# A change to a kernel

A Trainium2 kernel in raw Bass. Each change is traced through the code before it is run; then its result is given, and at the end why.

## The inputs

From the reference program:

~~~python
D_MODEL = 1024
BATCH = 1
SEQ = 256
DEPTH = 2
DEC_BATCH = 8
DEC_SEQ = 1
PAST_LEN = 2048
PAGE_SIZE = 128
SSD_HEADS = 16
SSD_HEAD_DIM = 64
SSD_INNER = SSD_HEADS * SSD_HEAD_DIM
SSD_GROUPS = 2
SSD_STATE = 128
SSD_CONV_DIM = SSD_INNER + 2 * SSD_GROUPS * SSD_STATE
CONV_WIDTH = 4
CHUNK = 128
LRU_HEADS = 16
LRU_BLOCK = 64
LRU_WIDTH = LRU_HEADS * LRU_BLOCK
LRU_C = 8.0
MIX_WIDTH = SSD_INNER + LRU_WIDTH
IN_WIDTH = SSD_INNER + SSD_CONV_DIM + SSD_HEADS + 2 * LRU_WIDTH
D_FF = 2816
N_EXPERTS = 8
TOP_K = 2
D_FF_EXPERT = 3584
N_DENSE = (DEPTH + 1) // 2
N_MOE = DEPTH // 2
EPS = 1e-6
kernel_name = "hymba_ssd_rglru_moe_step"
~~~

The reference program's inputs, by name, type and shape:

~~~text
x_prompt: float32 [1, 256, 1024]
x_sample: float32 [8, 1, 1024]
state_ssd: float32 [2, 8, 16, 64, 128]
state_ssd_conv: float32 [2, 8, 3, 1536]
state_lru: float32 [2, 8, 1024]
state_lru_conv: float32 [2, 8, 3, 1024]
ln_mix: float32 [2, 1024]
w_in: float32 [2, 1024, 4624]
ssd_conv_w: float32 [2, 4, 1536]
ssd_conv_b: float32 [2, 1536]
ssd_dt_bias: float32 [2, 16]
ssd_A_log: float32 [2, 16]
ssd_D: float32 [2, 16]
ssd_norm: float32 [2, 1024]
lru_conv_w: float32 [2, 4, 1024]
lru_conv_b: float32 [2, 1024]
lru_w_a: float32 [2, 16, 64, 64]
lru_b_a: float32 [2, 1024]
lru_w_x: float32 [2, 16, 64, 64]
lru_b_x: float32 [2, 1024]
lru_lambda: float32 [2, 1024]
lru_norm: float32 [2, 1024]
w_out: float32 [2, 2048, 1024]
ln_ffn: float32 [2, 1024]
ffn_w_gate: float32 [1, 1024, 2816]
ffn_w_up: float32 [1, 1024, 2816]
ffn_w_down: float32 [1, 2816, 1024]
moe_w_router: float32 [1, 1024, 8]
moe_w_gate: float32 [1, 8, 1024, 3584]
moe_w_up: float32 [1, 8, 1024, 3584]
moe_w_down: float32 [1, 8, 3584, 1024]
ln_final: float32 [1024]
~~~

## The kernel

This version passes the check below. Parts that the changes do not touch are left out, as marked.

~~~python
from contextlib import ExitStack
import concourse.bass as bass
from concourse import mybir
P = 128
F32 = mybir.dt.float32
F32R = mybir.dt.float32r
I32 = mybir.dt.int32
ALU = mybir.AluOpType
ACT = mybir.ActivationFunctionType
AX = mybir.AxisListType
LAYERS = 2
D = 1024
KD = D // P
TP, NB = 256, 8
T = TP + NB
Q = 128
NC = TP // Q
HEADS, HD, GROUPS, NS = 16, 64, 2, 128
CW = 4
XBC = 1536 // P
XT = 1024 // P
# ... lines 22 to 37 left out
SP, PE, ACTE, DVE = (mybir.EngineType.SP, mybir.EngineType.PE, mybir.EngineType.Activation, mybir.EngineType.DVE)
PASSES = 3
JOBS = NE * PASSES
PA = dict(ln_mix=0, conv_w=8, conv_b=56, ssd_norm=68, lru_norm=76, ln_ffn=84, b_a=92, b_x=100, lam=108)
# ... lines 42 to 45 left out
class BankPlan:
    def __init__(self):
        self.count = [0] * 8
        self.where = {}
    def add(self, bank, *name):
        assert name not in self.where, name
        self.where[name] = (bank, self.count[bank])
        self.count[bank] += 1
BA, BB, BN, Q0, Q1, Q2, Q3, Q4 = range(8)
SCAL_TILE = 4
XL_FIRST = 3
LRU_GATES_AT = 2
LRU_EXP_AT = 3
LRU_MULT_AT = 7
SAM_AT_Z = {-1: 0, 1: 1, 3: 2, 5: 3, 7: 4}
SAM_AT_GATE = {1: 5, 3: 6, 4: 7}
DECAY_AT_Z = {0: 0, 2: 1, 4: 2, 6: 3, 8: 4}
# ... lines 63 to 68 stand in the diff
    def tile(*name):
        pl.add((BA, BB)[tiles[0] % 2], *name)
        tiles[0] += 1
    samples = [0] * LAYERS
    def sample(l):
        pl.add((BN, Q0)[samples[l] % 2], "sam", l, samples[l])
        samples[l] += 1
    for m in range(KD):
        tile("x", m)
    for i in range(4):
        pl.add(Q0 + i, "par", i)
    for l in range(LAYERS):
        pl.add(BN, "ln_mix", l)
# ... lines 82 to 84 left out
        for m in range(XT):
            tile("xl", l, m)
            if m == SCAL_TILE:
                pl.add(Q0, "scal", l)
        for c in range(NC):
            for h in range(2):
                pl.add(Q1 + 2 * c + h, "xtok", l, c, h)
        pl.add(BN, "btok", l)
        pl.add(Q0, "cb", l)
        for c in range(NC):
            for g in range(GROUPS):
                pl.add(Q1 + 2 * c + g, "state", l, c, g)
        for i in range(5):
            pl.add((Q1, Q2, Q3, Q4, BN)[i], "rows", l, i)
        for i in range(2):
            pl.add((BN, Q0)[i], "final", l, i)
        sample(l)
        for g in range(GROUPS):
            tile("inter", l, g)
        for m in range(XT):
            tile("z", l, m)
            pl.add(Q1 + m % 4, "cum", l, m)
# ... lines 107 to 111 left out
                    tile("gx", l, mt)
        for m in range(XT):
            tile("gate", l, m)
            if m in SAM_AT_GATE:
                sample(l)
            if m == INTRA_AT:
# ... lines 118 to 130 stand in the diff
        if l == 0:
            for m in range(FT):
                tile("fg", m)
                tile("fu", m)
            for m in range(KD):
                tile("fd", m)
    pl.add(Q0, "logits")
    for t in range(3):
        for h in range(2):
            pl.add(Q1 + (2 * t + h) % 4, "hntok", t, h)
            pl.add((BA, BB)[(tiles[0] + h) % 2], "xtokf", t, h)
    pl.add(Q0, "rank")
    for i in range(2):
        pl.add(Q3 + i, "gather", i)
    return pl, tiles[0]
PLAN, TILES = plan_fills()
def dense_units():
    units = []
    def proj(kind, w, l, col, m_tiles, k_parts, last):
        for m in range(0, m_tiles, 2):
            for k0, kn in k_parts:
                units.append((w, l, k0, kn, col + m * P, last(m + 1)))
    for l in range(LAYERS):
# ... lines 154 to 160 stand in the diff
                units.append(("ffn_w_up", 0, 0, KD, m * P, ("fu", m + 1)))
            proj("fd", "ffn_w_down", 0, 0, KD, [(0, 8), (8, 8), (16, 6)], lambda m: ("fd", m))
    return units
UNITS = dense_units()
def expert_stream():
    out = []
# ... lines 167 to 178 left out
def trunk(nc, a, o):
    with ExitStack() as ctx:
        def sb(name, shape, dt=F32):
            return ctx.enter_context(nc.sbuf_tensor(name, shape, dt))
        def sem(name):
            return ctx.enter_context(nc.semaphore(name))
# ... lines 185 to 187 left out
        mean_d = sb("mean_d", [P, P])
        mean_g = sb("mean_g", [P, P])
        causal = sb("causal", [P, P])
        before = sb("before", [P, P])
# ... lines 192 to 194 left out
        sam_bc = sb("sam_bc", [P, 2, 4 * P])
        eps = sb("eps", [P, 1])
        scratch1 = sb("scratch1", [P, 1])
        w_router = sb("w_router", [P, KD, NE])
# ... lines 199 to 206 left out
        rs = sb("rs", [P, 3, T])
# ... lines 208 to 217 left out
        ypart = sb("ypart", [P, XT, NB, 8])
        ysam = sb("ysam", [P, XT, NB])
# ... lines 220 to 222 left out
        arena = mixer_ctx.enter_context(nc.sbuf_tensor("arena", [P, 27200], F32))
# ... lines 224 to 242 left out
        seg = carve(HEADS, NC, Q)
        xc = carve(XBC, T)
# ... lines 245 to 247 left out
        ig = carve(XT, T)
# ... lines 249 to 252 left out
        ysz = carve(XT, T)
# ... lines 254 to 258 left out
        ygl = carve(XT, T)
        dtx = carve(NC, HEADS, HD)
        hrow = arena[:, at[0] - NC * HEADS * HD:at[0] - NC * HEADS * HD + XT * P]
# ... lines 262 to 264 left out
        ytok = carve(NC, HEADS, HD)
        r_at = at[0]
        rg = carve(XT, T)
# ... lines 268 to 271 left out
        th = carve(XT, T)
# ... lines 273 to 276 left out
        states = carve(2, XT, NS)
        htf = carve(HEADS * HD)
        prod = htf.rearrange("p (m n) -> p m n", n=NS)
# ... lines 280 to 358 left out
        mult_arg = sem("mult_arg")
        mult_ready = sem("mult_ready")
        h_ready = sem("h_ready")
        sdecay_ready = sem("sdecay_ready")
        st_new = sem("st_new")
# ... lines 364 to 369 stand in the diff
        mix_ready = sem("mix_ready")
        final_out = sem("final_out")
        rows_out = sem("rows_out")
        hrows_out = sem("hrows_out")
        copies_out = sem("copies_out")
# ... lines 375 to 378 left out
        z_ready = sem("z_ready")
        yssd_ready = sem("yssd_ready")
        ylru_ready = sem("ylru_ready")
# ... lines 382 to 409 left out
        w_view = {k: a[k].rearrange("l (k p) n -> l p k n", p=P)
                  for k in ("w_in", "w_out", "ffn_w_gate", "ffn_w_up", "ffn_w_down")}
# ... lines 412 to 414 left out
        def col(l, table, name, i=0):
            base = 0 if table is PA else PA_ROWS
            c = base + table[name] + i
            return par[:, l, c:c + 1]
# ... lines 419 to 423 left out
            return par[:, l, c0:c0 + 192].rearrange("p (b k m) -> p k m b", b=NB, k=3)[:, k]
        moe0 = PLAN.count
        G_BANK, U_BANK, T_BANK, S_BANK = BA, BB, BN, Q0
        Y_BANKS, X_BANKS = (Q1, Q2), (Q3, Q4)
        block = ctx.enter_context(nc.Block())
# ... lines 429 to 434 stand in the diff
            eng.dma_start(x_in[0:NB, 2, :], a["x_sample"].rearrange("b a d -> (b a) d")).then_inc(x_landed, 16)
            np_loads = 0
            def rows(view, tile, r0, n):
                nonlocal np_loads
                eng.dma_start(par_in[r0:r0 + n, tile, :], view).then_inc(par_landed, 16)
                np_loads += 1
            for l in range(LAYERS):
                one = lambda name: a[name][l].rearrange("(m p) -> m p", p=P)
                for name, src in (("ln_mix", "ln_mix"), ("conv_b", "ssd_conv_b"), ("ssd_norm", "ssd_norm"),
                                  ("lru_norm", "lru_norm"), ("ln_ffn", "ln_ffn"), ("b_a", "lru_b_a"),
                                  ("b_x", "lru_b_x"), ("lam", "lru_lambda")):
                    v = one(src)
                    rows(v, 7 * l, PA[name], v.shape[0])
                rows(a["ssd_conv_w"][l].rearrange("k (m p) -> (k m) p", p=P), 7 * l, PA["conv_w"], CW * XBC)
# ... lines 449 to 459 left out
        def _(sp):
            for i, (w, l, k0, kn, c, last) in enumerate(UNITS):
# ... lines 462 to 465 left out
                dst = wring[:, s, 0:kn * 256].rearrange("p (k n) -> p k n", k=kn)
                sp.dma_start(dst, w_view[w][l, :, k0:k0 + kn, c:c + 256]).then_inc(w_landed[s], 16)
            def load(slot, view, e, k0, kn, c, cn):
                dst = wring[:, slot, :].rearrange("p (k n) -> p k n", k=kn)
                src = view[bass.ds(e, 1), :, k0:k0 + kn, c:c + cn].rearrange("a p k n -> p (a k) n")
                sp.dma_start(dst, src).then_inc(w_landed[slot], 16)
# ... lines 472 to 494 left out
        def _(pool):
            for dst, name in ((dt_bias, "ssd_dt_bias"), (a_neg, "ssd_A_log"), (d_skip, "ssd_D")):
                pool.dma_start(dst[:, :], a[name].rearrange("l h -> h l"), allow_slow_non_contiguous=True).then_inc(heads_landed, 16)
# ... lines 498 to 505 left out
            for dst, src, op, fill_with, base, pattern, mult in (
# ... lines 507 to 511 left out
                nc.gpsimd.affine_select(out=dst, in_=src, compare_op=op, fill=fill_with, base=base,
                                        pattern=pattern, channel_multiplier=mult).then_inc(consts_ready, 1)
            nc.gpsimd.memset(mean_d[:, :], 1.0 / D).then_inc(consts_ready, 1)
# ... lines 515 to 519 left out
            def load_states(l, b):
                pool.dma_start(states[:, b % 2, :, :], st_view(a["state_ssd"], l, b)
                               ).then_inc(st_landed[b % 2], 16)
            for l in range(LAYERS):
# ... lines 524 to 544 left out
                pool.dma_start(conv_p[l, 0], crow[0:3, :]).then_inc(rows_out, 16)
                pool.dma_start(conv_s[l, :, 2, :], crow[3:11, :]).then_inc(rows_out, 16)
                pool.dma_start(lconv_p[l, 0], lrow[0:3, :]).then_inc(rows_out, 16)
                pool.dma_start(lconv_s[l, :, 2, :], lrow[3:11, :]).then_inc(rows_out, 16)
                for i in range(2):
                    b, n = fill("final", l, i)
# ... lines 551 to 574 stand in the diff
                for i in range(2):
                    b, n = fill("hrows", l, i)
                    pool.wait_ge(evac[b], n + 1)
                pool.dma_start(lru_p[l], hrow[0:1, :]).then_inc(hrows_out, 16)
                pool.dma_start(lru_s[l], hrow[1:9, :]).then_inc(hrows_out, 16)
            pool.wait_ge(hrows_out, LAYERS * 32)
# ... lines 581 to 598 left out
        def _(pe):
            def begin(*name):
                b, n = fill(*name)
                if n:
                    pe.wait_ge(evac[b], n)
                return bank[b]
            def done(ins, *name):
                ins.then_inc(full[fill(*name)[0]], 1)
            def evacuated(*name):
                b, n = fill(*name)
                pe.wait_ge(evac[b], n + 1)
            def mm(out, lhsT, rhs, start=True, stop=True):
                return nc.tensor.matmul(out, lhsT, rhs, start=start, stop=stop)
            def flip(out, in_):
                k = in_.shape[0]
                return nc.tensor.transpose(out, in_, ident[0:k, 0:k])
            def unit_landed(i):
                s = slot_of_unit(i)
                before_it = sum(slot_of_unit(x) == s for x in range(i))
# ... lines 618 to 639 left out
            def mean_square(name, weight, squares, ready):
                out = begin(*name)
                for i, s in enumerate(squares):
                    ready(i)
                    ins = mm(out[:, 0:T], weight, s, start=i == 0, stop=i == len(squares) - 1)
                done(ins, *name)
# ... lines 646 to 660 left out
            for l in range(LAYERS):
# ... lines 662 to 713 left out
                for i in range(5):
                    out = begin("rows", l, i)
                    src = raw if i < 3 else xlraw
                    for q in range(4):
                        m = 4 * i + q if i < 3 else 4 * (i - 3) + q
                        ins = flip(out[0:11, q * P:(q + 1) * P], src[:, m, TP:TP + 11])
                    done(ins, "rows", l, i)
                for i in range(2):
                    out = begin("final", l, i)
                    evacuated("state", l, 1, i)
                    for q in range(4):
                        ins = flip(out[:, q * P:(q + 1) * P], htf[:, (4 * i + q) * P:(4 * i + q + 1) * P])
                    done(ins, "final", l, i)
                spread_sample(l, 0)
                for g in range(GROUPS):
                    out = begin("inter", l, g)
                    evacuated("state", l, 0, g)
                    done(mm(out[:, :], xc[:, XT + 2 + g, Q:2 * Q], ht0[:, 512 * g:512 * g + 512]), "inter", l, g)
                for m in range(XT):
                    project(("z", l, m), l, m, "z", lambda k: hn[:, k], KD)
                    out = begin("cum", l, m)
                    for i in range(2):
                        h = 2 * m + i
                        ins = mm(out[:, i * TP:(i + 1) * TP], ident[0:HEADS, h:h + 1].to_broadcast([HEADS, P]),
                                 dts[:, CUM, 0:TP])
                    done(ins, "cum", l, m)
                    if m in SAM_AT_Z:
                        spread_sample(l, SAM_AT_Z[m])
                    if m == LRU_GATES_AT:
                        pe.wait_ge(conv_ready, 22 * l + 22)
                        pe.wait_ge(gatew_landed, 64 * (l + 1))
                        for mt in range(XT):
                            for i, kind in enumerate(("ga", "gx")):
                                out = begin(kind, l, mt)
                                done(mm(out[:, 0:T], gate_w[:, i, mt, :], xlc[:, mt, :]), kind, l, mt)
                for m in range(XT):
                    project(("gate", l, m), l, m, "gate", lambda k: hn[:, k], KD)
                    if m in SAM_AT_GATE:
                        spread_sample(l, SAM_AT_GATE[m])
                    if m == INTRA_AT:
                        for c in range(NC):
                            for g in range(GROUPS):
                                out = begin("intra", l, c, g)
                                pe.wait_ge(seg_done, 8 * l + 4 * g + 4)
                                for i in range(8):
# ... lines 759 to 787 stand in the diff
                if l == 0:
                    for m in range(FT):
                        project(("fg", m), 0, m, "fg", lambda k: hn[:, k], KD, normed(m == 0, 8))
                        project(("fu", m), 0, m, "fu", lambda k: hn[:, k], KD)
                    for m in range(KD):
                        project(("fd", m), 0, m, "fd", lambda k: hid[:, k], FT,
                                (lambda k: evacuated("fu", k)) if m == 0 else None)
            out = begin("logits")
            pe.wait_ge(hn_ready, 32)
            pe.wait_ge(heads_landed, 64)
            for t in range(3):
                n = P if t < 2 else NB
                for k in range(KD):
                    ins = mm(out[0:n, t * NE:(t + 1) * NE], hn[:, k, t * P:t * P + n], w_router[:, k, :],
                             start=k == 0, stop=k == KD - 1)
            done(ins, "logits")
            for t in range(3):
                n = P if t < 2 else NB
                for h in range(2):
                    for kind, src in (("hntok", hn), ("xtokf", xT)):
                        out = begin(kind, t, h)
                        for i in range(4):
                            ins = flip(out[0:n, i * P:(i + 1) * P], src[:, 4 * h + i, t * P:t * P + n])
                        done(ins, kind, t, h)
            out = begin("rank")
# ... lines 813 to 818 left out
            done(ins, "rank")
# ... lines 820 to 872 left out
            def job(j):
                for s in range(STEPS):
# ... lines 875 to 884 left out
                    if s > 0:
                        down(s - 1, j, STREAM.index(("d", s - 1, 0)), n - 1)
# ... lines 887 to 889 left out
                def ready(i):
# ... lines 891 to 893 left out
                gather(ready, lambda ins, i: ins.then_inc(full[X_BANKS[i]], 1))
                pe.wait_ge(selg_ready, j + 1)
                pe.wait_ge(evac[S_BANK], moe0[S_BANK] + j * SCATTERS + 6)
                for t in range(3):
                    n = P if t < 2 else NB
                    ins = flip(bank[S_BANK][:, t * P:t * P + n], sel_g[0:n, t, :])
                ins.then_inc(full[S_BANK], 1)
                down(STEPS - 1, j, STREAM.index(("d", STEPS - 1, 0)), j * STEPS + STEPS - 1)
# ... lines 902 to 915 left out
        def _(act):
            def filled(*name):
                b, n = fill(*name)
                act.wait_ge(full[b], n + 1)
                return bank[b]
            def evacd(ins, *name):
                ins.then_inc(evac[fill(*name)[0]], 1)
            def evacuated(*name):
                b, n = fill(*name)
                act.wait_ge(evac[b], n + 1)
            def f(out, in_, fn=ACT.Copy, **kw):
                return nc.scalar.activation(out, in_, fn, **kw)
            def rms(name, i):
                out = filled(*name)
# ... lines 930 to 936 stand in the diff
                    v = states[:, b % 2, mt, :]
                    ins = f(v, v, scale=hexp[:, mt, b:b + 1])
                ins.then_inc(sdecay_ready, 1)
            load_inputs(act)
            act.wait_ge(consts_ready, 8)
            for m in range(KD):
                evacuated("x", m)
                f(sq[:, m], xT[:, m], ACT.Square).then_inc(sq_ready, 1)
            for l in range(LAYERS):
                rms(("ln_mix", l), 0)
# ... lines 947 to 953 left out
                for m in range(XBC + 1):
                    if m < XBC:
                        evacd(f(raw[:, m, 3:], filled("xbc", l, m)[:, 0:T]), "xbc", l, m)
                    if m > 0:
                        act.wait_ge(conv_ready, 22 * l + m)
                        f(xc[:, m - 1, 0:TP], xc[:, m - 1, 0:TP], ACT.Silu).then_inc(xc_ready, 1)
                act.wait_ge(conv_ready, 22 * l + 13)
                f(xc[:, :, TP:T], xc[:, :, TP:T], ACT.Silu).then_inc(xc_ready, 1)
# ... lines 962 to 965 left out
                for m in range(XL_FIRST):
                    evacd(f(xlraw[:, m, 3:], filled("xl", l, m)[:, 0:T]), "xl", l, m)
                act.wait_ge(dt_ready, l + 1)
                for c in range(NC):
                    f(dts[:, DEC, c * Q:(c + 1) * Q], dts[:, CUM, c * Q:(c + 1) * Q], ACT.Exp, scale=-1.0,
                      bias=dts[:, CUM, (c + 1) * Q - 1:(c + 1) * Q])
                f(sdt[:, 0:NB], dts[:, DTA, TP:T], ACT.Exp)
                f(dts[:, 3, 0:1], dts[:, CUM, TP - 1:TP], ACT.Exp).then_inc(dec_ready, 1)
                for m in range(XL_FIRST, XT):
                    evacd(f(xlraw[:, m, 3:], filled("xl", l, m)[:, 0:T]), "xl", l, m)
                evacuated("scal", l)
                f(ecum[:, :], tok[:, 4, :], ACT.Exp).then_inc(ecum_ready, 1)
                evacd(f(btok.rearrange("p c g n -> p (c g n)"), filled("btok", l)[:, :]), "btok", l)
                for g in range(GROUPS):
                    evacd(f(ht0[:, 512 * g:512 * g + 512], filled("state", l, 0, g)[:, :]), "state", l, 0, g)
                for i in range(5):
                    out = filled("rows", l, i)
                    dst = crow[0:11, 512 * i:512 * i + 512] if i < 3 else lrow[0:11, 512 * (i - 3):512 * (i - 3) + 512]
                    evacd(f(dst, out[0:11, :]), "rows", l, i)
                for i in range(2):
                    evacd(f(stf[:, 4 * i:4 * i + 4, :].rearrange("p m n -> p (m n)"), filled("final", l, i)[:, :]),
                          "final", l, i)
                for m in range(XT + 1):
                    if m < XT:
                        evacd(f(ysz[:, m, :], filled("z", l, m)[:, 0:T]), "z", l, m)
                    if m > 0:
                        evacuated("cum", l, m - 1)
                        f(seg[:, 2 * m - 2:2 * m], seg[:, 2 * m - 2:2 * m], ACT.Exp).then_inc(segexp_ready, 1)
                    if m in DECAY_AT_Z:
                        start_sample(l, DECAY_AT_Z[m])
                    if m == LRU_GATES_AT:
                        act.wait_ge(rows_out, 64 * (l + 1))
                        act.wait_ge(final_out, 16 * (l + 1))
                        for mt in range(XT):
                            evacd(f(rg[:, mt, :], filled("ga", l, mt)[:, 0:T], ACT.Sigmoid, bias=col(l, PA, "b_a", mt)),
                                  "ga", l, mt)
                            evacd(f(ig[:, mt, :], filled("gx", l, mt)[:, 0:T], ACT.Sigmoid, bias=col(l, PA, "b_x", mt)),
                                  "gx", l, mt)
                        for i in range(2):
                            evacuated(("ga", "gx")[i], l, XT - 1)
                    if 0 <= m - LRU_EXP_AT < XT // 2:
                        pair = (2 * (m - LRU_EXP_AT), 2 * (m - LRU_EXP_AT) + 1)
                        for mt in pair:
# ... lines 1009 to 1014 stand in the diff
                        start_sample(l, DECAY_AT_GATE[m])
                    if m == INTRA_AT:
                        act.wait_ge(mult_arg, l + 1)
                        f(th[:, :, :], th[:, :, :], ACT.Sqrt).then_inc(mult_ready, 1)
# ... lines 1019 to 1037 stand in the diff
                rms(("ln_ffn", l), 0)
                if l == 0:
                    for m in range(FT):
                        evacd(f(silu_t[:, m % 2, :], filled("fg", m)[:, 0:T], ACT.Silu), "fg", m)
                    for m in range(KD):
                        evacuated("fd", m)
                        f(sq[:, m], xT[:, m], ACT.Square).then_inc(sq_ready, 1)
            def high_part(i):
                return f(xg_hi[:, i], bank[X_BANKS[i]][:, :]).then_inc(xg_hi_ready, 1)
            for t in range(3):
                n = P if t < 2 else NB
                for h in range(2):
                    evacd(f(acc[0:n, t, 512 * h:512 * h + 512], filled("xtokf", t, h)[0:n, :]), "xtokf", t, h)
# ... lines 1051 to 1055 left out
            def used(j, p):
# ... lines 1057 to 1062 left out
                elif mat == "d":
# ... lines 1064 to 1073 left out
            def job(j, first_split=0):
                for p in range(PER_JOB + SPLITS):
# ... lines 1076 to 1084 left out
                    if (mat, h) == ("g", 1):
# ... lines 1086 to 1088 left out
                        f(act_g[:, s % 2, :], bank[G_BANK][:, :], ACT.Silu).then_inc(evac[G_BANK], 1)
# ... lines 1090 to 1112 left out
            for t in range(3):
                n = P if t < 2 else NB
                act.wait_ge(acc_done, 2 * t + 2)
                f(square_t[0:n, :], acc[0:n, t, :], ACT.Square, accum_out=ssum[0:n, t:t + 1]).then_inc(act_step, 1)
# ... lines 1117 to 1120 left out
        def _(dve):
            steps = [0]
            V = nc.vector
            def link(ins):
                steps[0] += 1
                ins.then_inc(dve_step, 1)
                dve.wait_ge(dve_step, steps[0])
            def filled(*name):
                b, n = fill(*name)
                dve.wait_ge(full[b], n + 1)
                return bank[b]
            def evacd(ins, *name):
                ins.then_inc(evac[fill(*name)[0]], 1)
            def evacuated(*name):
                b, n = fill(*name)
                dve.wait_ge(evac[b], n + 1)
            def stt(out, in0, scalar, in1, op0=ALU.mult, op1=ALU.add):
                return V.scalar_tensor_tensor(out=out, in0=in0, scalar=scalar, in1=in1, op0=op0, op1=op1)
            def tt(out, in0, in1, op):
                return V.tensor_tensor(out, in0, in1, op)
            def over(ap, *shape):
                return ap.unsqueeze(len(ap.shape)).broadcast_to(list(ap.shape) + list(shape))
            def softplus_tail(u, w, lw):
                link(V.tensor_scalar(w, w, -1.0, TINY, ALU.add, ALU.add))
                link(V.reciprocal(w, w))
                link(stt(lw, lw, TINY, w, ALU.add, ALU.mult))
# ... lines 1147 to 1149 left out
            for m in range(KD):
                evacd(V.tensor_copy(xT[:, m, :], filled("x", m)[:, 0:T]), "x", m)
            for g in range(4):
                out = filled("par", g)
                for i in range(4 * g, min(4 * g + 4, 14)):
                    l, r = i // 7, par_rows(i)
                    c0 = sum(par_rows(x) for x in range(i % 7))
                    ins = V.tensor_copy(par[:, l, c0:c0 + r], out[:, (i % 4) * P:(i % 4) * P + r])
                evacd(ins, "par", g)
                evacuated("par", g)
            def normed(name, l, gain):
                evacuated(*name)
                link(V.reciprocal(rs[:, 0, :], rs[:, 0, :]))
                for k in range(KD):
                    stt(hn[:, k, :], xT[:, k, :], col(l, PA, gain, k), rs[:, 0, :], ALU.mult, ALU.mult
                        ).then_inc(hn_ready, 1)
            def conv(l, src, dst, table, w, b, tiles, m):
                link(V.tensor_scalar(dst[:, m, 0:TP], src[:, m, 0:TP], col(l, table, w, m), col(l, table, b, m),
                                     ALU.mult, ALU.add))
                for k in range(1, CW):
                    ins = stt(dst[:, m, 0:TP], src[:, m, k:k + TP], col(l, table, w, k * tiles + m), dst[:, m, 0:TP])
# ... lines 1171 to 1173 left out
            def conv_sample(l, src, dst, table, w, b, tiles, state):
                c0 = (0 if table is PA else PA_ROWS)
                cols = lambda name, i: par[:, l, c0 + table[name] + i:c0 + table[name] + i + tiles]
                t0, t1 = cs_t[:, 0, 0:tiles, :], cs_t[:, 1, 0:tiles, :]
                link(tt(t0, state(l, 0), over(cols(w, 0), NB), ALU.mult))
                for k in range(1, CW):
                    x = state(l, k) if k < CW - 1 else src[:, :, 3 + TP:3 + T]
                    link(tt(t1, x, over(cols(w, k * tiles), NB), ALU.mult))
                    link(tt(t0, t0, t1, ALU.add))
                tt(dst[:, :, TP:T], t0, over(cols(b, 0), NB), ALU.add).then_inc(conv_ready, 1)
            def state(l, b):
                dve.wait_ge(sdecay_ready, 8 * l + b + 1)
                st = states[:, b % 2]
                for m in range(XT):
# ... lines 1188 to 1193 stand in the diff
                    lam = par[:, :, PA["lam"]:PA["lam"] + XT]
                    dve.wait_ge(lam_step, 1)
                    link(V.tensor_scalar(a_neg[:, :], a_neg[:, :], -1.0, None, ALU.mult))
                    stt(lam_t[:, 0], lam, -1.0, lam, ALU.mult, ALU.min).then_inc(lam_step, 1)
                    dve.wait_ge(lam_step, 3)
                    V.tensor_scalar(lam_t[:, 2], lam_t[:, 1], 1.0, None, ALU.add).then_inc(lam_step, 1)
# ... lines 1200 to 1207 left out
                for m in range(XBC):
                    evacuated("xbc", l, m)
                    conv(l, raw, xc, PA, "conv_w", "conv_b", XBC, m)
                conv_sample(l, raw, xc, PA, "conv_w", "conv_b", XBC, ssd_state_cols)
                out = filled("dt", l)
                evacd(V.tensor_scalar(dts[:, 0, :], out[0:HEADS, 0:T], dt_bias[:, l:l + 1], None, ALU.add), "dt", l)
                evacuated("dt", l)
                stt(dts[:, 1, :], dts[:, 0, :], -1.0, dts[:, 0, :], ALU.mult, ALU.min).then_inc(dt_arg, 1)
# ... lines 1216 to 1219 left out
                link(stt(dts[:, DT, :], dts[:, 0, :], 0.0, dts[:, 3, :], ALU.max, ALU.add))
                link(V.tensor_scalar(dts[:, DTA, :], dts[:, DT, :], a_neg[:, l:l + 1], None, ALU.mult))
                for c in range(NC):
                    ins = V.tensor_tensor_scan(dts[:, CUM, c * Q:(c + 1) * Q], ones[0:HEADS, :],
                                               dts[:, DTA, c * Q:(c + 1) * Q], 0.0, ALU.mult, ALU.add)
                ins.then_inc(dt_ready, 1)
                V.tensor_copy(sdt[:, NB:2 * NB], dts[:, DT, TP:T])
# ... lines 1227 to 1229 left out
                for m in range(XT):
                    if m == XL_FIRST:
                        dve.wait_ge(dec_ready, l + 1)
                        tt(dts[:, WDEC, 0:TP], dts[:, DT, 0:TP], dts[:, DEC, 0:TP], ALU.mult)
# ... lines 1234 to 1252 left out
                out = filled("cb", l)[:, :].rearrange("p (i t) -> p i t", t=Q)
                evacd(tt(cbm.rearrange("p c g t -> p (c g) t"), out,
                         causal[:, :].unsqueeze(1).broadcast_to([P, 4, Q]), ALU.mult), "cb", l)
                for g in range(GROUPS):
                    evacuated("state", l, 0, g)
                    hs = slice(512 * g, 512 * g + 512)
                    link(tt(htf[:, hs].rearrange("p (h d) -> p h d", d=HD), ht0[:, hs].rearrange("p (h d) -> p h d", d=HD),
                            over(tok[:, 6, 8 * g:8 * g + 8], HD), ALU.mult))
                    out = filled("state", l, 1, g)
                    evacd(tt(htf[:, hs], htf[:, hs], out[:, :], ALU.add), "state", l, 1, g)
                dve.wait_ge(ecum_ready, l + 1)
                for g in range(GROUPS):
                    out = filled("inter", l, g)[:, :].rearrange("p (h d) -> p h d", d=HD)
                    evacd(tt(ytok[:, 1, 8 * g:8 * g + 8, :], out, over(ecum[:, 8 * g:8 * g + 8], HD), ALU.mult),
                          "inter", l, g)
                for m in range(XT + 1):
                    if m < XT:
                        out = filled("cum", l, m)
                        for i in range(2):
                            h = 2 * m + i
                            for c in range(NC):
                                ins = V.tensor_scalar(seg[:, h, c, :], out[:, i * TP + c * Q:i * TP + (c + 1) * Q],
                                                      tok[:, 3 * c + 1, h:h + 1], 0.0, ALU.subtract, ALU.min)
                        evacd(ins, "cum", l, m)
                    if m > 0:
                        dve.wait_ge(segexp_ready, 8 * l + m)
                        g = (m - 1) // 4
                        v = seg[:, 2 * m - 2:2 * m]
                        tt(v, v, cbm[:, :, g, :].unsqueeze(1).broadcast_to([P, 2, NC, Q]), ALU.mult
                           ).then_inc(seg_done, 1)
                    if m in STATE_AT_Z:
                        state(l, STATE_AT_Z[m])
                    if m == LRU_MULT_AT:
                        dve.wait_ge(lru_exp, XT * (l + 1))
                        for m0, m1_ in ((0, 3), (3, 6), (6, 8)):
                            n = (m1_ - m0) * T
                            flat = lambda x: x[:, m0:m1_, :].rearrange("p m t -> p (m t)")
                            tmp = rs.rearrange("p m t -> p (m t)")[:, 0:n]
                            link(tt(tmp, flat(rg), flat(rg), ALU.mult))
                            ins = stt(flat(th), tmp, 1.0, flat(th), ALU.add, ALU.mult)
                            if m1_ < XT:
                                link(ins)
                        ins.then_inc(mult_arg, 1)
# ... lines 1296 to 1306 stand in the diff
                for m in range(XT):
# ... lines 1308 to 1316 stand in the diff
                        m = 2 * i + q
# ... lines 1318 to 1344 stand in the diff
                if l == 0:
                    for m in range(FT):
                        evacuated("fg", m)
                        evacd(tt(hid[:, m, :], silu_t[:, m % 2, :], filled("fu", m)[:, 0:T], ALU.mult), "fu", m)
                    for m in range(KD):
                        evacd(tt(xT[:, m, :], xT[:, m, :], filled("fd", m)[:, 0:T], ALU.add), "fd", m)
# ... lines 1351 to 1353 left out
            evacd(V.tensor_copy(logit[0:NB, 2, :], out[0:NB, 2 * NE:3 * NE]), "logits")
            evacuated("logits")
            for t in range(3):
                l_f = logit[:, t, :].unsqueeze(1).broadcast_to([P, NE, NE])
# ... lines 1358 to 1361 left out
            low = low_index[:, :, :].unsqueeze(1).broadcast_to([P, 3, NE, NE])
            link(tt(cmp_b[:, :, :, :], cmp_b[:, :, :, :], low, ALU.mult))
            link(tt(cmp_a[:, :, :, :], cmp_a[:, :, :, :], cmp_b[:, :, :, :], ALU.add))
            link(V.reduce_sum(picked[:, :, :], cmp_a[:, :, :, :], AX.X))
            link(V.tensor_scalar(picked[:, :, :], picked[:, :, :], float(1.5), None, ALU.is_lt))
            tt(picked[:, :, :], picked[:, :, :], over(valid[:, :], NE), ALU.mult).then_inc(picks_ready, 1)
            link(V.reduce_max(m1[:, :], logit[:, :, :], AX.X))
            tt(ex[:, :, :], logit[:, :, :], over(m1[:, :], NE), ALU.subtract).then_inc(max_ready, 1)
            for t in range(3):
                n = P if t < 2 else NB
                for h in range(2):
                    evacd(V.tensor_copy(hntok[0:n, t, 512 * h:512 * h + 512], filled("hntok", t, h)[0:n, :]),
# ... lines 1374 to 1377 left out
            link(V.reduce_sum(gsum[:, :], gates[:, :, :], AX.X))
            link(V.tensor_scalar(gsum[:, :], gsum[:, :], TINY, None, ALU.max))
            link(V.reciprocal(gsum[:, :], gsum[:, :]))
            link(tt(gates[:, :, :], gates[:, :, :], over(gsum[:, :], NE), ALU.mult))
            out = filled("rank")
            link(V.reduce_max(most[:, 0:1], out[:, 3 * NE:4 * NE], AX.X))
            evacd(V.tensor_copy(position[:, :, :], out[:, 0:3 * NE].rearrange("p (t e) -> p t e", e=NE)), "rank")
            evacuated("rank")
# ... lines 1386 to 1496 left out
    arrays, ins, outs = {}, {}, []
# ... lines 1498 to 1500 left out
        ins[name] = nc.dram_tensor(f"in_{name}", v.shape, mybir.dt.from_np(v.dtype), kind="ExternalInput").ap()
# ... lines 1502 to 1506 left out
~~~

## The check

Each version is built for the chip and then run in the instruction-level simulator with its race detector on. The run must end, and the outputs must be finite and agree with the reference within bounds. A version can fail by a data race, a semaphore race, a deadlock, NaN or inf, wrong values, a read of memory that it has not written, or a refusal by the build. The simulator fills memory that was never written with NaN and refuses most reads of bytes that still belong to an earlier tile. The race detector takes semaphore waits and drains, with what follows from them, as order. Queue order serves between TensorE's matmuls and transposes, except in the row-tile case below; on another engine it does not order a compute instruction's write after an earlier compute instruction's read, whatever the distance. It also counts as data races, when nothing orders them, two engines on one PSUM bank and 32-partition quadrant, reads included; two matmuls from different row tiles of one tiling mode into one bank and quadrant; and two Pool instructions in which different Q7 cores both read or both write the same 16 partitions, the cores being counted from each operand's start partition. A wait on an engine's compute instruction covers its earlier compute instructions. Most reads of SBUF or PSUM bytes last written under another tensor's name are refused, padding included.

## Change 1, to the kernel above

~~~diff
--- before.py
+++ after.py
@@ -63,6 +63,10 @@
 DECAY_AT_GATE = {2: 5, 4: 6, 5: 7}
 STATE_AT_Z = {1: 0, 3: 1, 5: 2, 7: 3}
 INTRA_AT = 1
+YT_AT = 3
+HROWS_AT = 5
+LRU_EARLY = 6
+BY_VECTOR = (5, 7)
 def plan_fills():
     pl = BankPlan()
     tiles = [0]
@@ -118,13 +122,15 @@
                 for c in range(NC):
                     for g in range(GROUPS):
                         pl.add(Q1 + 2 * c + g, "intra", l, c, g)
-        for i in range(4):
-            pl.add(Q1 + i, "yT", l, i)
+            if m == YT_AT:
+                for i in range(4):
+                    pl.add(Q1 + i, "yT", l, i)
+            if m == HROWS_AT:
+                for i in range(2):
+                    pl.add(Q2 + i, "hrows", l, i)
+        pl.add(Q1, "lru_norm", l)
         for g in range(GROUPS):
             pl.add((BN, Q0)[g], "ssd_norm", l, g)
-        pl.add(Q1, "lru_norm", l)
-        for i in range(2):
-            pl.add(Q2 + i, "hrows", l, i)
         for m in range(KD):
             tile("out", l, m)
         pl.add(BN, "ln_ffn", l)
@@ -154,7 +160,7 @@
         whole = [(0, KD)]
         for kind, col, n in (("xbc", COL_XBC, XBC), ("xl", COL_XL, XT), ("z", COL_Z, XT), ("gate", COL_GATE, XT)):
             proj(kind, "w_in", l, col, n, whole, lambda m, kind=kind, l=l: (kind, l, m))
-        proj("out", "w_out", l, 0, KD, [(0, 8), (8, 8)], lambda m, l=l: ("out", l, m))
+        proj("out", "w_out", l, 0, KD, [(8, 8), (0, 8)], lambda m, l=l: ("out", l, m))
         if l == 0:
             for m in range(0, FT, 2):
                 units.append(("ffn_w_gate", 0, 0, KD, m * P, ("fg", m + 1)))
@@ -364,6 +370,7 @@
         ysam_ready = sem("ysam_ready")
         half_done = sem("half_done")
         prod_ready = sem("prod_ready")
+        vprod_ready = sem("vprod_ready")
         ysq_ready = sem("ysq_ready")
         lsq_ready = sem("lsq_ready")
         nrm_ready = sem("nrm_ready")
@@ -429,6 +436,13 @@
         def slot_of_unit(i):
             return (i - len(UNITS)) % RING
         landed0 = [sum(slot_of_unit(i) == s for i in range(len(UNITS))) for s in range(RING)]
+        def c_read(eng, l, b):
+            if b in BY_VECTOR:
+                eng.wait_ge(vprod_ready, len(BY_VECTOR) * l + BY_VECTOR.index(b) + 1)
+            else:
+                eng.wait_ge(prod_ready, by_pool(l, b))
+        def by_pool(l, b):
+            return (NB - len(BY_VECTOR)) * l + sum(x not in BY_VECTOR for x in range(b + 1))
         def load_inputs(eng):
             eng.dma_start(x_in[:, 0:2, :], a["x_prompt"].rearrange("a (t p) d -> p (a t) d", p=P)
                            ).then_inc(x_landed, 16)
@@ -551,24 +565,27 @@
                     pool.wait_ge(evac[b], n + 1)
                 pool.dma_start(ssd_p[l, 0].rearrange("(m b) p n -> (b p) m n", b=2), stf[:, :, :]
                                ).then_inc(final_out, 16)
-                halves = 24 * l
+                halves = 18 * l
                 for b in range(NB):
                     st = states[:, b % 2]
                     pool.wait_ge(st_new, 8 * l + b + 1)
                     pool.dma_start(st_view(ssd_s, l, b), st).then_inc(st_stored[b % 2], 16)
-                    c_all = sam_bc[:, b % 2, 2 * P:].rearrange("p (g n) -> p g n", g=GROUPS)
-                    nc.gpsimd.tensor_tensor(
-                        prod.rearrange("p (g m) n -> p g m n", g=GROUPS), st.rearrange("p (g m) n -> p g m n", g=GROUPS),
-                        c_all.unsqueeze(2).broadcast_to([P, GROUPS, 4, NS]), ALU.mult).then_inc(prod_ready, 1)
-                    pool.wait_ge(prod_ready, 8 * l + b + 1)
-                    for w in (64, 32, 16):
-                        nc.gpsimd.tensor_tensor(prod[:, :, 0:w], prod[:, :, 0:w], prod[:, :, w:2 * w], ALU.add
-                                                ).then_inc(half_done, 1)
-                        halves += 1
-                        pool.wait_ge(half_done, halves)
-                    nc.gpsimd.tensor_tensor(ypart[:, :, b, :], prod[:, :, 0:8], prod[:, :, 8:16], ALU.add
-                                            ).then_inc(ysam_ready, 1)
-                    pool.wait_ge(ysam_ready, 8 * l + b + 1)
+                    if b not in BY_VECTOR:
+                        c_all = sam_bc[:, b % 2, 2 * P:].rearrange("p (g n) -> p g n", g=GROUPS)
+                        nc.gpsimd.tensor_tensor(
+                            prod.rearrange("p (g m) n -> p g m n", g=GROUPS), st.rearrange("p (g m) n -> p g m n", g=GROUPS),
+                            c_all.unsqueeze(2).broadcast_to([P, GROUPS, 4, NS]), ALU.mult).then_inc(prod_ready, 1)
+                        c_read(pool, l, b)
+                        for w in (64, 32, 16):
+                            nc.gpsimd.tensor_tensor(prod[:, :, 0:w], prod[:, :, 0:w], prod[:, :, w:2 * w], ALU.add
+                                                    ).then_inc(half_done, 1)
+                            halves += 1
+                            pool.wait_ge(half_done, halves)
+                        nc.gpsimd.tensor_tensor(ypart[:, :, b, :], prod[:, :, 0:8], prod[:, :, 8:16], ALU.add
+                                                ).then_inc(ysam_ready, 1)
+                        pool.wait_ge(ysam_ready, by_pool(l, b))
+                    elif b + 2 < NB:
+                        c_read(pool, l, b)
                     if b + 2 < NB:
                         pool.wait_ge(st_stored[b % 2], 64 * l + 16 * (b // 2 + 1))
                         load_states(l, b + 2)
@@ -759,29 +776,32 @@
                                     h = 8 * g + i
                                     ins = mm(out[:, i * HD:(i + 1) * HD], seg[:, h, c, :], dtx[:, c, h, :])
                                 done(ins, "intra", l, c, g)
-                for c in range(NC):
-                    for g in range(GROUPS):
-                        evacuated("intra", l, c, g)
-                for i in range(4):
-                    out = begin("yT", l, i)
-                    for mm_ in range(2):
+                    if m == YT_AT:
                         for c in range(NC):
-                            h = 2 * (2 * i + mm_)
-                            ins = flip(out[:, mm_ * TP + c * Q:mm_ * TP + (c + 1) * Q], ytok[:, c, h:h + 2, :])
-                    done(ins, "yT", l, i)
+                            for g in range(GROUPS):
+                                evacuated("intra", l, c, g)
+                        for i in range(4):
+                            out = begin("yT", l, i)
+                            for mm_ in range(2):
+                                for c in range(NC):
+                                    h = 2 * (2 * i + mm_)
+                                    ins = flip(out[:, mm_ * TP + c * Q:mm_ * TP + (c + 1) * Q], ytok[:, c, h:h + 2, :])
+                            done(ins, "yT", l, i)
+                    if m == HROWS_AT:
+                        pe.wait_ge(h_ready, l + 1)
+                        for i in range(2):
+                            out = begin("hrows", l, i)
+                            for q in range(4):
+                                ins = flip(out[0:9, q * P:(q + 1) * P], th[:, 4 * i + q, TP - 1:T])
+                            done(ins, "hrows", l, i)
+                mean_square(("lru_norm", l), mean_d[:, :], [rg[:, m] for m in range(XT)],
+                            lambda i: pe.wait_ge(lsq_ready, 2 * l + 1 + (i >= LRU_EARLY)))
                 for g in range(GROUPS):
                     mean_square(("ssd_norm", l, g), mean_g[:, :], [xc[:, 4 * g + i] for i in range(4)],
-                                lambda i: pe.wait_ge(ysq_ready, l + 1))
-                mean_square(("lru_norm", l), mean_d[:, :], [rg[:, m] for m in range(XT)],
-                            lambda i: pe.wait_ge(lsq_ready, l + 1))
-                for i in range(2):
-                    out = begin("hrows", l, i)
-                    for q in range(4):
-                        ins = flip(out[0:9, q * P:(q + 1) * P], th[:, 4 * i + q, TP - 1:T])
-                    done(ins, "hrows", l, i)
+                                lambda i: pe.wait_ge(ysq_ready, 2 * l + 2))
                 for m in range(KD):
                     project(("out", l, m), l, m, "out",
-                            lambda k: ysz[:, k] if k < XT else ygl[:, k - XT], 2 * XT,
+                            lambda k: ygl[:, k] if k < XT else ysz[:, k - XT], 2 * XT,
                             (lambda k: pe.wait_ge(mix_ready, 16 * l + k + 1)) if m == 0 else None)
                 mean_square(("ln_ffn", l), mean_d[:, :], [sq[:, m] for m in range(KD)],
                             lambda i: pe.wait_ge(sq_ready, 16 * l + 8 + i + 1))
@@ -930,7 +950,7 @@
                 evacd(f(rs[:, i, :], out[:, 0:T], ACT.Sqrt, bias=eps[:, :]), *name)
             def start_sample(l, b):
                 if 8 * l + b >= 2:
-                    act.wait_ge(prod_ready, 8 * l + b - 1)
+                    c_read(act, l, b - 2) if b >= 2 else c_read(act, l - 1, b + 6)
                 evacd(f(sam_bc[:, b % 2, :], filled("sam", l, b)[:, :]), "sam", l, b)
                 act.wait_ge(st_landed[b % 2], 16 * (4 * l + b // 2 + 1))
                 for mt in range(XT):
@@ -1009,6 +1029,9 @@
                             f(th[:, mt, :], rg[:, mt, :], ACT.Tanh, scale=ndecay8[:, l, mt:mt + 1])
                         for mt in pair:
                             f(rg[:, mt, :], rg[:, mt, :], ACT.Exp, scale=decay8[:, l, mt:mt + 1]).then_inc(lru_exp, 1)
+                for i in range(2):
+                    evacuated("z", l, XT - 1 - i)
+                f(ysz[:, :, :], ysz[:, :, :], ACT.Silu).then_inc(z_ready, 1)
                 for m in range(XT):
                     evacd(f(ygl[:, m, :], filled("gate", l, m)[:, 0:T], ACT.Gelu_apprx_tanh), "gate", l, m)
                     if m in DECAY_AT_GATE:
@@ -1019,19 +1042,20 @@
                         for g in range(GROUPS):
                             evacd(f(ytok[:, 0, 8 * g:8 * g + 8, :].rearrange("p h d -> p (h d)"),
                                     filled("intra", l, 0, g)[:, :]), "intra", l, 0, g)
-                for i in range(2):
-                    evacuated("z", l, XT - 1 - i)
-                f(ysz[:, :, :], ysz[:, :, :], ACT.Silu).then_inc(z_ready, 1)
-                act.wait_ge(yssd_ready, l + 1)
-                f(xc[:, 0:XT, :], ysz[:, :, :], ACT.Square).then_inc(ysq_ready, 1)
-                act.wait_ge(ylru_ready, l + 1)
-                f(rg[:, :, :], ygl[:, :, :], ACT.Square).then_inc(lsq_ready, 1)
+                    if m == HROWS_AT:
+                        for i in range(2):
+                            out = filled("hrows", l, i)
+                            evacd(f(hrow[0:9, 512 * i:512 * i + 512], out[0:9, :]), "hrows", l, i)
+                def squares(dst, src, ready, count, done_):
+                    act.wait_ge(ready, count)
+                    f(dst, src, ACT.Square).then_inc(done_, 1)
+                squares(rg[:, 0:LRU_EARLY, :], ygl[:, 0:LRU_EARLY, :], ylru_ready, 2 * l + 1, lsq_ready)
+                squares(rg[:, LRU_EARLY:, :], ygl[:, LRU_EARLY:, :], ylru_ready, 2 * l + 2, lsq_ready)
+                squares(xc[:, 0:XT, 0:TP], ysz[:, :, 0:TP], yssd_ready, 2 * l + 1, ysq_ready)
+                squares(xc[:, 0:XT, TP:T], ysz[:, :, TP:T], yssd_ready, 2 * l + 2, ysq_ready)
+                rms(("lru_norm", l), 2)
                 for g in range(GROUPS):
                     rms(("ssd_norm", l, g), g)
-                rms(("lru_norm", l), 2)
-                for i in range(2):
-                    out = filled("hrows", l, i)
-                    evacd(f(hrow[0:9, 512 * i:512 * i + 512], out[0:9, :]), "hrows", l, i)
                 for m in range(KD):
                     evacuated("out", l, m)
                     f(sq[:, m], xT[:, m], ACT.Square).then_inc(sq_ready, 1)
@@ -1188,6 +1212,15 @@
                     g = m // 4
                     ins = stt(st[:, m, :], sam_bc[:, b % 2, g * P:(g + 1) * P], sdx[:, m, b:b + 1], st[:, m, :])
                 ins.then_inc(st_new, 1)
+            def read_state(l, b):
+                dve.wait_ge(st_new, 8 * l + b + 1)
+                scratch = seg.rearrange("p h c t -> p (h c t)")[:, 0:XT * NS]
+                c_all = sam_bc[:, b % 2, 2 * P:].rearrange("p (g n) -> p g n", g=GROUPS)
+                tt(scratch.rearrange("p (g m n) -> p g m n", g=GROUPS, n=NS),
+                   states[:, b % 2].rearrange("p (g m) n -> p g m n", g=GROUPS),
+                   c_all.unsqueeze(2).broadcast_to([P, GROUPS, 4, NS]), ALU.mult).then_inc(vprod_ready, 1)
+                c_read(dve, l, b)
+                link(V.reduce_sum(ysam[:, :, b:b + 1], scratch.rearrange("p (m n) -> p m n", n=NS), AX.X))
             for l in range(LAYERS):
                 normed(("ln_mix", l), l, "ln_mix")
                 if l == 0:
@@ -1296,11 +1329,6 @@
                 dve.wait_ge(mult_arg, l + 1)
                 link(tt(ig[:, :, :], ig[:, :, :], xlc[:, :, :], ALU.mult))
                 state(l, 4)
-                for g in range(GROUPS):
-                    evacuated("inter", l, g)
-                    out = filled("intra", l, 1, g)[:, :].rearrange("p (h d) -> p h d", d=HD)
-                    v = ytok[:, 1, 8 * g:8 * g + 8, :]
-                    evacd(tt(v, v, out, ALU.add), "intra", l, 1, g)
                 dve.wait_ge(mult_ready, l + 1)
                 link(V.memset(th[:, :, 0:1], 1.0))
                 link(tt(ig[:, :, :], ig[:, :, :], th[:, :, :], ALU.mult))
@@ -1308,9 +1336,15 @@
                     V.tensor_tensor_scan(th[:, m, 0:TP], rg[:, m, 0:TP], ig[:, m, 0:TP], 0.0, ALU.mult, ALU.add)
                 h0 = par[:, l, PA_ROWS + PB["h0"]:PA_ROWS + PB["h0"] + 64].rearrange("p (b m) -> p m b", b=NB)
                 link(tt(th[:, :, TP:T], rg[:, :, TP:T], h0, ALU.mult))
-                link(tt(th[:, :, TP:T], th[:, :, TP:T], ig[:, :, TP:T], ALU.add))
-                for b in (5, 6, 7):
-                    state(l, b)
+                tt(th[:, :, TP:T], th[:, :, TP:T], ig[:, :, TP:T], ALU.add).then_inc(h_ready, 1)
+                for g in range(GROUPS):
+                    evacuated("inter", l, g)
+                    out = filled("intra", l, 1, g)[:, :].rearrange("p (h d) -> p h d", d=HD)
+                    v = ytok[:, 1, 8 * g:8 * g + 8, :]
+                    evacd(tt(v, v, out, ALU.add), "intra", l, 1, g)
+                state(l, 5)
+                read_state(l, 5)
+                state(l, 6)
                 for i in range(4):
                     out = filled("yT", l, i)
                     for q in range(2):
@@ -1318,27 +1352,38 @@
                         ins = stt(xc[:, m, 0:TP], xc[:, m, 0:TP], hexp[:, m, 2 * NB:2 * NB + 1],
                                   out[:, q * TP:(q + 1) * TP])
                     evacd(ins, "yT", l, i)
+                for i in range(4):
+                    evacuated("yT", l, i)
+                dve.wait_ge(z_ready, l + 1)
+                tt(ysz[:, :, 0:TP], ysz[:, :, 0:TP], xc[:, 0:XT, 0:TP], ALU.mult).then_inc(yssd_ready, 1)
+                dve.wait_ge(h_ready, l + 1)
+                for i in range(2):
+                    evacuated("gate", l, LRU_EARLY - 1 - i)
+                tt(ygl[:, 0:LRU_EARLY, :], ygl[:, 0:LRU_EARLY, :], th[:, 0:LRU_EARLY, :], ALU.mult).then_inc(ylru_ready, 1)
+                state(l, 7)
+                read_state(l, 7)
+                for i in range(2):
+                    evacuated("gate", l, XT - 1 - i)
+                tt(ygl[:, LRU_EARLY:, :], ygl[:, LRU_EARLY:, :], th[:, LRU_EARLY:, :], ALU.mult).then_inc(ylru_ready, 1)
                 link(tt(xc[:, 0:XT, TP:T], xc[:, 0:XT, TP:T],
                         hexp[:, :, 2 * NB:2 * NB + 1].broadcast_to([P, XT, NB]), ALU.mult))
-                dve.wait_ge(ysam_ready, 8 * l + 8)
-                link(V.reduce_sum(ysam[:, :, :], ypart[:, :, :, :], AX.X))
+                dve.wait_ge(ysam_ready, 6 * (l + 1))
+                for b0, b1 in ((0, 5), (6, 7)):
+                    ins = V.reduce_sum(ysam[:, :, b0:b1], ypart[:, :, b0:b1, :], AX.X)
+                link(ins)
                 link(tt(xc[:, 0:XT, TP:T], xc[:, 0:XT, TP:T], ysam[:, :, :], ALU.add))
-                dve.wait_ge(z_ready, l + 1)
-                tt(ysz[:, :, :], ysz[:, :, :], xc[:, 0:XT, :], ALU.mult).then_inc(yssd_ready, 1)
-                for i in range(2):
-                    evacuated("gate", l, XT - 1 - i)
-                tt(ygl[:, :, :], ygl[:, :, :], th[:, :, :], ALU.mult).then_inc(ylru_ready, 1)
-                for g in range(GROUPS):
-                    evacuated("ssd_norm", l, g)
-                link(V.reciprocal(rs[:, 0:2, :], rs[:, 0:2, :]))
-                for m in range(XT):
-                    stt(ysz[:, m, :], ysz[:, m, :], col(l, PA, "ssd_norm", m), rs[:, m // 4, :], ALU.mult, ALU.mult
-                        ).then_inc(mix_ready, 1)
+                tt(ysz[:, :, TP:T], ysz[:, :, TP:T], xc[:, 0:XT, TP:T], ALU.mult).then_inc(yssd_ready, 1)
                 evacuated("lru_norm", l)
                 link(V.reciprocal(rs[:, 2, :], rs[:, 2, :]))
                 for m in range(XT):
                     stt(ygl[:, m, :], ygl[:, m, :], col(l, PA, "lru_norm", m), rs[:, 2, :], ALU.mult, ALU.mult
                         ).then_inc(mix_ready, 1)
+                for g in range(GROUPS):
+                    evacuated("ssd_norm", l, g)
+                    link(V.reciprocal(rs[:, g, :], rs[:, g, :]))
+                    for m in range(4 * g, 4 * g + 4):
+                        stt(ysz[:, m, :], ysz[:, m, :], col(l, PA, "ssd_norm", m), rs[:, g, :], ALU.mult, ALU.mult
+                            ).then_inc(mix_ready, 1)
                 for m in range(KD):
                     evacd(tt(xT[:, m, :], xT[:, m, :], filled("out", l, m)[:, 0:T], ALU.add), "out", l, m)
                 normed(("ln_ffn", l), l, "ln_ffn")
~~~

### Trace

1. Hunks in order.
 - Constants: `YT_AT`, `HROWS_AT`, `LRU_EARLY`, `BY_VECTOR`.
 - Plan: yT (Q1..Q4) moves to gate m=3, hrows (Q2, Q3) to gate m=5, `lru_norm` (Q1) before `ssd_norm` (BN, Q0).
 - Units: the two halves of `w_out` swap.
 - New semaphore `vprod_ready`; helpers `c_read`, `by_pool`.
 - Pool: samples 5 and 7 leave its product path; `halves` is 18 per layer.
 - PE: yT and hrows move, norms and out operands are reordered, waits on h, lsq and ysq change.
 - ACT: sample guard, earlier z Silu, hrows copies, split squares, rms order.
 - DVE: `read_state` through the start of `seg`, earlier h, split gating products, mix order.

2. Bank order. Plan per gate m: tile, sample, intra (m=1), yT (m=3), hrows (m=5), then `lru_norm`, `ssd_norm`. PE code: project, `spread_sample`, intra, yT, hrows, `mean_square` for lru, then ssd. The two agree. On Q2 the sequence is intra(0,1), yT 1, hrows 0; Q3 has intra(1,0), yT 2, hrows 1; Q1 has intra(0,0), yT 0, `lru_norm`. Each `begin` waits `evac[b]` up to its own fill number, so no fill overtakes an evacuation.

3. Semaphore counts. `by_pool(l,b)`: (0,0)=1, (0,4)=5, (0,6)=6, (0,7)=6, (1,0)=7. Pool increments `prod_ready` and `ysam_ready` six times a layer, and `halves` 6×3=18. DVE waits `ysam_ready, 6 * (l + 1)`: 6, then 12. `vprod_ready` for (0,5),(0,7),(1,5),(1,7) is 1,2,3,4. `ylru_ready`, `yssd_ready`, `lsq_ready` and `ysq_ready` each rise twice a layer, matching the 2l+1 and 2l+2 waits. Each has a single incrementing engine.

4. Can the moved work lock up?
 - PE at gate 3 waits for all intra evacuations. ACT empties c=0 at m=1; DVE empties c=1 after `mult_ready`, given at ACT m=1, and after `state(l, 4)`, whose decay is ACT's at z step 8. Neither needs PE past m=2.
 - PE at m=5 needs `h_ready`, given before DVE's intra add, and Q2/Q3 emptied of yT 1 and 2. DVE reaches yT after states 5 and 6. Sample 6 was spread at PE m=3 before yT and decayed at ACT m=4, which waits on Pool's product for 4.
 - ACT m=5 starts sample 7, spread at PE m=4. It waits vprod for 5, already behind DVE's path, and `st_landed`, which Pool gives after `c_read(pool, l, 5)` and the store. hrows comes next on ACT.
 - `state(l, 7)` on DVE needs that decay and gates 4 and 5, all available. The early `z_ready` needs only z tiles.
 No cycle appears.

5. `read_state` scratch. `seg` holds 16·2·128=4096 elements; `[:, 0:XT * NS]` takes 1024, heads 0 to 3. PE reads these in the intra matmuls. DVE has waited `filled("intra", l, 1, g)` for both g, and PE's c=1, g=1 group is its last intra matmul, so all reads are behind that wait. ACT's Exp and DVE's multiply reach PE through `seg_done`. The next layer's first writes over these bytes follow DVE's `link(V.reduce_sum(...))`: DVE's own directly, and ACT's of `raw` through `hn_ready` and PE's xbc fills. Bytes and name are unchanged: same arena, initialised.

6. Operand rules. The product has two SBUF inputs, both on 128 partitions from 0, so the different-quadrant hang in the Trainium skill's VectorE page does not arise. The shape is the one Pool used. The reduction is [P,8,128] into `ysam[:, :, b:b+1]`, 8 elements per partition; `most[:, 0:1]` also reduces into a trailing size-one view. Columns 0..4 and 6 come from ypart and 5 and 7 from `read_state`, so all eight are written before the add. Columns 5 and 7 of ypart are no longer written, but (0,5) and (6,7) skip them.

7. `sam_bc` reuse. ACT overwrites slot b%2 after `c_read` of b-2. b=7 waits vprod for 5; l=1, b=0 waits by_pool(0,6)=6; l=1, b=1 waits vprod(0,7)=2. Both the C reader and the earlier B reader are behind those.

8. `states` reuse. Slot 1 after sample 5: Pool's `elif b + 2 < NB: c_read(pool, l, b)` orders the load of 7 after DVE's read. After sample 7 Pool waits for nothing from DVE's read: `b + 2 < NB` is false. Does the layer 1 load of b=1 overtake `read_state(0, 7)`? The hrows wait does not order it, since ACT empties hrows at m=5, before that read. The `c_read(act, l - 1, b + 6)` guards ACT only. The first loads of a layer stand in lines 524 to 544, left out; whether another wait precedes them there is not shown. This is the open risk.

9. prod/htf. The last Pool use is b=6; DVE's `ysam_ready` wait covers it before the next layer's htf write. Pool's next ypart writes follow `st_new` of layer 1, after DVE's sums.

10. hrow overlays the start of dtx. ACT writes it at m=5 after `filled("hrows")`, which is PE work after the intra reads of dtx. `th` is final at `h_ready`: the last add carries the increment, and the scans are earlier DVE work. The next dtx write needs the hrows DMAs done; lines 1234 to 1252 are left out and the change does not delay those DMAs.

11. Split squares. ACT overwrites rg 0:6 after the first `ylru_ready`; DVE's rg reads precede it. xc 0:TP is squared over while DVE works on xc TP:T, disjoint bytes. `mean_square` waits 2l+1 for i<6 and 2l+2 from 6, and ssd waits 2l+2 throughout. DVE scales ygl only after `evacuated("lru_norm")`, an ACT instruction after all the squares, and ysz likewise after ssd.

12. rs. ACT writes rs[:,2], then rs[:,0] and rs[:,1]; DVE's rs scratch use was before `ylru_ready`. Per-g reciprocals are linked before use. The ln_ffn write of rs[:,0] follows the out evacuations, which come after DVE's mix.

13. Out projection. Units now bring rows 8..15 first, and the operand gives ygl for k<8. In the concatenation SSD rows come first, so rows 8..15 pair with ygl, provided `project` pairs units by stream position; its body is left out. `mix_ready` rises ygl first, matching k.

14. Weighing. Counts, banks, waits and aliases close on the printed lines. The riskiest new access is DVE's product in `read_state(l, 7)`, on both sides. Its `seg` write is closed by `filled("intra", l, 1, g)`; its read of `states[:, 1]` against the next layer's load rests on unseen lines. If nothing there orders the load, the result would be a data race. The explicit `c_read` elsewhere makes a guarded load somewhat likelier, so a pass is forecast with that reservation.

Verdict before the run: it passes the check (chance of passing: 60 in 100).

### Result

The version failed with a data race.

~~~text
RaceCondition: Single-core race (core 0)
WRITE(arena) without proper synchronization with prior op READ(arena) which is DVE instruction #312, but this WRITE is only synchronized with DVE instructions through #311. The current op is SDMA packets on SWDGE queue 0 (qPoolDynamic) engines 0,1,2,3,4,5,6,7,8,9,10,11,12,13,14,15 (#40 on engine 0).
Prior Instruction I-7835 : DVE TensorTensor wait:S[st_new]>=8 out=[dt.float32@arena_set:[[27200, 128], [1, 1024]]] in=[dt.float32@arena_set+25080:[[27200, 128], [1, 1024]], dt.float32@sam_bc_set+768:[[1024, 128], [128, 2], [0, 4], [1, 128]]] op=AluOpType.mult  update:S[vprod_ready]++1
Current Instruction I-1306 :  PL DMACopy wait:S[st_stored1]>=64 out=[dt.float32@arena_set+25080:[[27200, 128], [128, 8], [1, 128]]] in=[dt.float32@in_state_ssd_set+1179648:[[128, 128], [16384, 8], [1, 128]]] queue=qPoolDynamic mode=Copy oob_is_err=True cce_op=AluOpType.bypass single_packet=False ant_dge_precooked=False  update:S[st_landed1]+=16
~~~

## Trying a fix

Step 8 found it: the prior READ, DVE #312, is `read_state(0, 7)`, the TensorTensor that raises `vprod_ready`; the WRITE, on qPoolDynamic, is layer 1's load of b=1 at arena+25080. Its `st_stored1` wait of 64 covers the stores, not that read, so Pool lacks a `vprod_ready` wait.

~~~diff
--- before.py
+++ after.py
@@ -585,5 +585,5 @@
                                                 ).then_inc(ysam_ready, 1)
                         pool.wait_ge(ysam_ready, by_pool(l, b))
-                    elif b + 2 < NB:
+                    else:
                         c_read(pool, l, b)
                     if b + 2 < NB:
~~~

Pool now waits for `vprod_ready` 2 and 4 after samples 7. The layer 1 load of slot 1 comes after that wait in Pool's program order, so it must follow that wait. No new cycle shows: `read_state(l, 7)` needs `st_new`, which DVE raises itself, and Pool has already issued the store. No count or space changes. A second fault in layer 1 or in left-out lines could still surface, but the printed lines show none, so a pass is likelier. Chance of passing: 83 in 100.

The patched version passed the check.

The run confirms that the one-line patch closes the race and that the check finds no further fault. It cures the fault: Pool now waits for the reader before the slot is refilled. Pool's hrows stores of the layer now stand behind the product of sample 7 as well. The layer 1 wait after sample 7 guards no state load, since no layer follows.

## Why change 1 failed

The deciding rule is that a load into a slot must be ordered after every reader of it; here the wait on the slot's store does not cover DVE's product, which reads the slot too. Formerly Pool made the product itself and waited `prod_ready`. The Trainium skill's overview calls unsynchronised access to one memory a real hazard, so on a chip the load could overwrite the state while DVE still reads it, giving wrong sample outputs. The store of sample 7 and DVE's product both follow `st_new`, and in the failed version nothing orders one of them against the other.

The trace in hindsight. Step 8 found the exact hole: "After sample 7 Pool waits for nothing from DVE's read: `b + 2 < NB` is false." Step 14 then forecast a pass because `c_read` guards elsewhere made "a guarded load somewhat likelier". That inference had no line behind it.

The printed diff argued the other way. `vprod_ready` is created by this change, and the diff shows every line that it alters, so unaltered lines cannot wait on it. Pool's only wait on it was the one in the `elif`. The old kernel needed no other wait there, since Pool itself was the reader and had waited `prod_ready` for its product. Only an incidental wait on work that follows DVE's read could have saved the load, and no printed line showed one ahead of it.

Step 8 also says that ACT empties hrows "before that read". Nothing orders those two either way; its conclusion, that the hrows wait does not order the load, stands. The counts in step 3 recount correctly.

To carry over. When a buffer's read moves to another engine, check that every later load into that buffer is ordered after the new reader, by a wait on it or on work that follows its read. Include the last trips, whose slots the next layer's first loads refill.
